# A change to a kernel

A Trainium2 kernel in raw Bass. Each change is traced through the code before it is run; then its result is given, and at the end why.

## The inputs

From the reference program:

~~~python
D_MODEL = 1024
BATCH = 1
SEQ = 512
DEPTH = 1
CHUNK = 64
Q_BLOCK = 128
PLE_DIM = 256
EPS = 1e-6
NEG_INF = -1e30
MLA_HEADS = 8
MLA_Q_RANK = 256
MLA_KV_RANK = 128
MLA_NOPE = 64
MLA_ROPE = 32
MLA_QK = MLA_NOPE + MLA_ROPE
MLA_V = 64
ROPE_THETA = 10000.0
DIFF_HEADS = 4
DIFF_QK = 64
DIFF_V = 2 * DIFF_QK
MIX_WIDTH = MLA_HEADS * MLA_V + DIFF_HEADS * DIFF_V
NUM_BUCKETS = 32
MAX_DISTANCE = 1024
D_FF = 2816
CONV_WIDTH = 3
OFF_Q_LAT = 0
OFF_KV_LAT = OFF_Q_LAT + MLA_Q_RANK
OFF_K_ROPE = OFF_KV_LAT + MLA_KV_RANK
OFF_DIFF_Q = OFF_K_ROPE + MLA_ROPE
OFF_DIFF_K = OFF_DIFF_Q + DIFF_HEADS * 2 * DIFF_QK
OFF_DIFF_V = OFF_DIFF_K + DIFF_HEADS * 2 * DIFF_QK
IN_COLS = OFF_DIFF_V + DIFF_HEADS * DIFF_V
ATT_HEADS = 8
ATT_HEAD_DIM = 128
KV_LATENT = 256
IDX_HEADS = 8
IDX_DIM = 64
TOPK_MAX = 256
ATT_SCALE = ATT_HEAD_DIM ** -0.5
INDEX_SCALE = (IDX_HEADS ** -0.5) * (IDX_DIM ** -0.5)
DN_HEADS = 8
DN_DK = 128
DN_DV = 128
CONV_WIDTH_2 = 4
N_GROUPS = 4
EXPERT_TOPK = 2
def setup_inputs(seed=0):
    out = dict(first_inputs(seed))
    for name, value in second_inputs(seed + 1).items():
        if name != "x":
            out[name + "_2"] = value
    return out
def setup_inputs(seed=0):
    import zlib
    import numpy as np
    out = dict(_drawn_inputs(seed))
    spreads = {}
    factors = {'q_lat_norm_g': 4.518,
     'kv_lat_norm_g': 3.022,
     'mla_q_norm_g': 3.865,
     'mla_k_norm_g': 3.995,
     'lambda_q2': 7.09,
     'conv_b': 4.727,
     'ple_norm_g': 2.765,
     'b_ada_2': 3.912,
     'kv_norm_g_2': 22.82,
     'dn_norm_g_2': 22.091}
    for name, (base, spread) in spreads.items():
        noise = np.random.default_rng([zlib.crc32(name.encode()), seed]).standard_normal(out[name].shape)
        drawn = base * np.exp(spread * noise) if base else spread * noise
        out[name] = jnp.asarray(drawn.astype(out[name].dtype))
    for name, factor in factors.items():
        out[name] = (out[name] * factor).astype(out[name].dtype)
    return out
~~~

## The kernel

This version passes the check below. Parts that the changes do not touch are left out, as marked.

~~~python
import math
from collections import Counter
from contextlib import ExitStack
import numpy as np
import concourse.bass as bass
from concourse import mybir
ALU = mybir.AluOpType
ACT = mybir.ActivationFunctionType
AX = mybir.AxisListType
F32 = mybir.dt.float32
I32 = mybir.dt.int32
P = 128
SEQ, D = 512, 1024
NT, KD = SEQ // P, D // P
# ... lines 15 to 28 left out
CONV2 = 4
GROUPS, PER_GROUP = 4, 8
EXPERTS, EFF = 32, 512
OFF_QATT = 0
OFF_CKV = 1024
OFF_QIDX = OFF_CKV + KV_LAT
OFF_KIDX = OFF_QIDX + IDX_H * IDX_D
OFF_WIDX = OFF_KIDX + IDX_D
OFF_QKV = OFF_WIDX + IDX_H
OFF_AB = OFF_QKV + 3 * 1024
OFF_Z = OFF_AB + 16
OFF_GATE = OFF_Z + 1024
N_IN2 = OFF_GATE + 2048
# ... lines 42 to 55 stand in the diff
        out[name] = (at, n)
        at += n
    return out, at
CONSTS, N_CONST = layout([
    ("ident", 128),
    ("upper", 128), ("upper_strict", 128), ("lower", 128), ("ones", 128), ("iota", 128),
    ("token", NT), ("block_start", BLOCKS + 1), ("key_bias", EXPERTS),
    ("cos", NT * 16), ("sin", NT * 16), ("chunk_mask", 512), ("causal_mask", 512),
    ("level0", 128), ("level0_t", 128), ("levels_t", 6 * 128)])
COLS, N_COLS = layout([
    ("attn_norm_g", KD), ("ffn_norm_g", KD), ("ple_norm_g", KD), ("q_lat_norm_g", 2),
    ("kv_lat_norm_g", 1), ("kv_norm_g_2", 2), ("c_2", KD), ("conv_b", FT), ("b_ada_2", 48),
    ("conv_w", CONV1 * FT), ("conv_w_2", CONV2 * 24)])
# ... lines 69 to 72 left out
def shape_constants():
    c = np.zeros((P, N_CONST), np.float32)
    def put(name, v):
        a, n = CONSTS[name]
        c[:, a:a + n] = np.asarray(v, np.float32).reshape(P, n)
    i, j = np.arange(P)[:, None], np.arange(P)[None, :]
    put("ident", i == j)
    freq = (np.float32(10000.0) ** (-np.arange(16, dtype=np.float32) / np.float32(16))).astype(np.float32)
    ang = np.arange(SEQ, dtype=np.float32)[:, None] * freq
    put("cos", np.cos(ang).reshape(NT, P, 16).transpose(1, 0, 2))
    put("sin", np.sin(ang).reshape(NT, P, 16).transpose(1, 0, 2))
    diag = np.zeros((P, 512), np.float32)
    diag[:, 384:] = np.where(j // CHUNK <= i // CHUNK, 0.0, NEG)
    put("chunk_mask", diag)
    diag[:, 384:] = np.where(j <= i, 0.0, NEG)
    put("causal_mask", diag)
    put("upper", i <= j)
    put("upper_strict", i < j)
    put("lower", i >= j)
    put("ones", np.ones((P, P)))
    put("iota", np.broadcast_to(j, (P, P)))
# ... lines 94 to 101 stand in the diff
    put("level0", level(0))
    put("level0_t", level(0).T)
    put("levels_t", np.concatenate([level(n).T for n in range(1, 7)], axis=1))
    rel = np.arange(640) - 511
    half, exact = BUCKETS // 2, BUCKETS // 4
    n = np.abs(rel)
    big = exact + (np.log(np.maximum(n, 1).astype(np.float32) / np.float32(exact))
                   / np.float32(math.log(MAX_DISTANCE / exact)) * np.float32(half - exact)).astype(np.int32)
    bucket = (rel > 0) * half + np.where(n < exact, n, np.minimum(big, half - 1))
    one_hot = (bucket[None, :] == np.arange(BUCKETS)[:, None]).astype(np.float32)
    return c, one_hot
def build(nc, t, out):
    SC1 = [nc.dram_tensor("relative_bias_lines", (P, DIFF_H, 640), F32, kind="Internal").ap(),
           nc.dram_tensor("x_rows", (SEQ, D), F32, kind="Internal").ap(),
           nc.dram_tensor("expert_rows", (2 * SEQ, D), F32, kind="Internal").ap()]
    bias_line, x_rows, y_rows = SC1
    with ExitStack() as ctx:
        def sem(name):
            return ctx.enter_context(nc.semaphore(name))
        FREE_FLOATS = 53096
        mem = ctx.enter_context(nc.sbuf_tensor("mem", [P, FREE_FLOATS], F32))
        top = [0]
        def place(at, *dims):
            n = int(np.prod(dims))
            assert at + n <= FREE_FLOATS, (at, dims)
            v = mem[:, at:at + n]
            if len(dims) == 2:
                v = v.rearrange("p (a b) -> p a b", a=dims[0])
            if len(dims) == 3:
                v = v.rearrange("p (a b c) -> p a b c", a=dims[0], b=dims[1])
            return v
        def keep(*dims):
            at = top[0]
            top[0] += int(np.prod(dims))
            return place(at, *dims)
# ... lines 137 to 139 left out
        gate_rows = keep(2, D)
# ... lines 141 to 143 left out
        x = keep(NT, D)
        work = top[0]
# ... lines 146 to 149 left out
        def column(name, k=None):
            a, n = COLS[name]
            return col[:, a:a + n] if k is None else col[:, a + k:a + k + 1]
# ... lines 153 to 157 left out
        def tiny(n):
            a = cut["tiny"]
            cut["tiny"] += n
            assert cut["tiny"] <= 640
# ... lines 162 to 179 left out
        SLOT, SLOTS = 4096, 3
        ring = work
        hT = place(ring + SLOTS * SLOT, KD, SEQ)
        A0 = ring + (SLOTS + 1) * SLOT
        def areas(parts):
            at, o = A0, {}
            for name, dims in parts:
                o[name] = place(at, *dims)
                at += int(np.prod(dims))
            assert at <= FREE_FLOATS, (at, FREE_FLOATS)
# ... lines 190 to 194 left out
        heads = place(pT_at, 2, 768)
        square = place(pT_at + 1536, 1024)
        latT = place(pT_at + 2560, 3, SEQ)
        rope_t = S1["s"][:, 0, :].rearrange("p (a b c) -> p a b c", a=4, b=8)
        xn = S1["pT"].rearrange("p a b c -> p (a b c)")[:, 0:2 * D].rearrange("p (a b) -> p a b", a=2)
# ... lines 200 to 204 left out
        staging = place(ring + SLOTS * SLOT, 3, P)
        cond_b = place(A0 + 24192, KD, P)
        flat_s = S1["s"].rearrange("p a b -> p (a b)")
        one_hot, rel_table = flat_s[:, 512:1152], flat_s[:, 1152:1156]
        rel_wide = flat_s[:, 1156:1668].rearrange("p (a b) -> p a b", a=4)
        bias_head = S1["yT"].rearrange("p a b -> p (a b)")[:, 0:4 * 640].rearrange("p (a b) -> p a b", a=4)
        S2 = areas([("act", (FT, SEQ)), ("conv", (2, SEQ)),
                    ("sig", (2, SEQ)), ("tmp", (SEQ,)), ("p", (NT, PLE)), ("pleT", (2, SEQ)), ("xn", (2, D))])
        S3 = areas([("qT", (8, SEQ)), ("q_idx", (4, SEQ)), ("k_idx", (SEQ,)), ("small", (NT, 344)),
                    ("kvT", (2, SEQ)), ("kT", (8, SEQ)), ("v", (NT, D)), ("sel", (3, SEQ)),
                    ("score", (SEQ,)), ("s", (3, SEQ)), ("pT", (1, NT, SEQ))])
        S4 = areas([("yT", (8, SEQ)), ("dnT", (8, SEQ)), ("q", (HG, SEQ)), ("k", (HG, SEQ)), ("v", (HG, SEQ)),
                    ("z", (NT, HG * DH))]
                   + [(n, (HG, P)) for n in ("tmp", "decay", "A", "AT", "qk", "qkT", "k_tail", "k_bg", "v_b",
                                             "X", "XT", "L0", "L1", "u", "wT", "state")]
# ... lines 220 to 227 stand in the diff
            a = at[0]
            at[0] += int(np.prod(dims))
            return place(a, *dims)
        def wide_at(i):
            return place(PLACE_AT[i], KD, EFF)
        def down_at(i):
            return place(PLACE_AT[i], EFF // P, D)
        xg = moe(D)
        xgT = moe(2, KD, P)
        hb = moe(EFF)
# ... lines 238 to 245 stand in the diff
        choice = [moe(NT, 32), moe(NT, 32)]
        rank = moe(NT, 32)
        n_of_e, key, place_of, row_of, past, spare_n, spare_end, jump = (moe(32) for _ in range(8))
        dest_all = moe(2 * NT)
        dest = [dest_all[:, 0:NT], dest_all[:, NT:2 * NT]]
        count, place_in = moe(2 * NT), moe(2 * NT)
        gate_of = [moe(NT), moe(NT)]
        token_key = moe(2, NT)
        r_m1, r_m2, r_t = moe(NT), moe(NT), moe(NT)
        rev = moe(8)
        order_f = moe(EXPERTS + SPARE)
        w_route = place(M0 + 3 * D, KD, 36)
        flat_T = xgT.rearrange("p a b c -> p (a b c)")
        ge = flat_T[:, 0:2 * NT * (BLOCKS + 1)].rearrange("p (a b) -> p a b", a=2 * NT)
        in_block = flat_T[:, 512:512 + 2 * NT * BLOCKS].rearrange("p (a b) -> p a b", a=2 * NT)
        both, wide = (flat_T[:, a:a + NT * 32].rearrange("p (a b) -> p a b", a=NT) for a in (768, 896))
        slot_row, slot_past = flat_T[:, 1024:1024 + BLOCKS], flat_T[:, 1088:1088 + BLOCKS]
        slot_hot = xg.rearrange("p (a b) -> p a b", a=2 * NT)
        pairs_of = place(M0 + 3 * D, EXPERTS, EXPERTS)
        assert BLOCKS == EXPERTS
        ints = ctx.enter_context(nc.sbuf_tensor("ints", [P, 3 * BLOCKS + SPARE + 1], I32))
        slot_token = ints[:, 0:BLOCKS]
        order_i = ints[:, BLOCKS:2 * BLOCKS + SPARE]
        slot_to = ints[:, 2 * BLOCKS + SPARE:3 * BLOCKS + SPARE]
        spare_i = ints[:, 3 * BLOCKS + SPARE:3 * BLOCKS + SPARE + 1]
        banks = [ctx.enter_context(nc.psum_tensor(f"bank{i}", [P, 512], F32)) for i in range(8)]
        dve_full, dve_free = sem("dve_ring_full"), sem("dve_ring_free")
        act_full, act_free = sem("act_ring_full"), sem("act_ring_free")
        loaded = sem("inputs_loaded")
        x_loaded = sem("x_loaded")
        p_loaded = sem("p_loaded")
        ln_loaded = sem("ln_rows_loaded")
        ln2_loaded = sem("ln_rows_2_loaded")
        route_loaded = sem("route_weights_loaded")
        w_full = [sem(f"weights_in_slot{i}") for i in range(SLOTS)]
        w_free = sem("weights_used_early")
        dve_step, act_step, pool_step = sem("dve_step"), sem("act_step"), sem("pool_step")
        var_ready, std_ready = sem("variance_ready"), sem("deviation_ready")
        tp_ready = sem("rows_to_transpose_ready")
        s_ready, e_ready, p_ready = sem("scores_masked"), sem("scores_exp"), sem("probabilities_ready")
        silu_in, silu_out = sem("conv_ready"), sem("silu_ready")
        sig_out, sig_used = sem("gates_ready"), sem("gates_used")
        to_act, from_act = sem("dve_to_act"), sem("act_to_dve")
        to_pe = sem("dve_to_pe")
        to_pool, from_pool = sem("dve_to_pool"), sem("pool_to_pe")
        line_out, bias_in = sem("bias_line_written"), sem("bias_loaded")
        x_spilled = sem("x_rows_written")
        expand_loaded = sem("expansion_weights_loaded")
        items = []
        def w3(ap):
            return ap.rearrange("(k p) n -> p k n", p=P)
        def item(name, *loads):
            items.append((name, loads))
        def slot_view(n, k, width, extra=0):
            return place(ring + (n % SLOTS) * SLOT + extra, k, width)
        def add(name, src, k, width):
            n = len(items)
            item(name, (slot_view(n, k, width), w3(src)))
        W = {k: v[0] if len(v.shape) > 2 or k.startswith("w_") else v for k, v in t.items()}
# ... lines 305 to 312 left out
        for a, n in ff_chunks:
            add("gate", W["w_gate"][:, a:a + n], KD, n)
            add("up", W["w_up"][:, a:a + n], KD, n)
        down_parts = [(0, 8), (8, 8), (16, 6)]
        for c in range(2):
            for k0, nk in down_parts:
                add("down", W["w_down"][k0 * P:(k0 + nk) * P, c * 512:(c + 1) * 512], nk, 512)
        add("ple_proj", W["w_ple_proj"], 2, D)
# ... lines 321 to 323 left out
        n = len(items)
# ... lines 325 to 331 left out
        n = len(items)
# ... lines 333 to 341 left out
        for c in range(2):
            for name, src in (("gate_a", wi2[:, OFF_GATE + c * 512:OFF_GATE + (c + 1) * 512]),
                              ("br_a", W["w_br_att_2"][:, c * 512:(c + 1) * 512]),
                              ("gate_d", wi2[:, OFF_GATE + D + c * 512:OFF_GATE + D + (c + 1) * 512]),
                              ("br_d", W["w_br_dn_2"][:, c * 512:(c + 1) * 512])):
                add(name, src, KD, 512)
        for c in range(2):
            add("out2", W["w_out_2"][:, c * 512:(c + 1) * 512], KD, 512)
        slot_total, slot_need = Counter(), []
        for n, (_, loads) in enumerate(items):
            slot_total[n % SLOTS] += 16 * len(loads)
            slot_need.append(slot_total[n % SLOTS])
        item_done = []
        mark = {}
        units = [(h, q) for h in range(8) for q in range(NT)]
        diff_units = [(h, q) for h in range(DIFF_H) for q in range(NT)]
        def spare_blocks(eng):
            return eng.value_load(spare_i[0:1, 0:1], min_val=0, max_val=SPARE)
        def members(b):
            if b < SINGLES:
                return (b,)
# ... lines 363 to 375 stand in the diff
        mod_written, mod_back = sem("modulation_written"), sem("modulation_by_row")
        place_full = [sem(f"expert_weights_in_place{i}") for i in range(PLACES)]
        gate_full, up_full, silu_done, hb_ready = (sem(n) for n in ("gate_full", "up_full", "silu_done", "hidden"))
        ht_full, ht_taken, y_full = sem("hidden_turned"), sem("hidden_turned_taken"), sem("y_full")
        y0_taken, y1_taken = sem("y_left_taken"), sem("y_right_taken")
        y_stored = [sem(f"y_stored{i}") for i in range(2)]
        y_back = [sem(f"y_gathered{q}") for q in range(NT)]
        x_done, out_stored = sem("x_done"), sem("out_stored")
        tables_ready, experts_known = sem("tables_ready"), sem("experts_known")
        def flat(v):
            return v.rearrange("p a b -> p (a b)")
        def inner_at(v, n):
            return v.to_broadcast([P, v.shape[1], n])
        flat_y = S1["yT"].rearrange("p a b -> p (a b)")
        wq = flat_y[:, 0:1536].rearrange("p (a b) -> p a b", a=2)
        wkv = flat_y[:, 1536:2560].rearrange("p (a b) -> p a b", a=1)
# ... lines 392 to 395 left out
        for name, (a, n) in COLS.items():
            k = 0
            src = t[name]
            src = src.rearrange("a b n -> (a b n)") if len(src.shape) == 3 else src.rearrange("a n -> (a n)")
            src = src.rearrange("(r p) -> r p", p=P)
            while k < n:
                g, r = divmod(a + k, P)
                m = min(n - k, P - r)
                first_loads.append((staging[r:r + m, g, :], src[k:k + m, :]))
                k += m
        for name, (a, n) in ROWS.items():
            first_loads.append((rows(name), spread(name, n)))
        for j in range(2):
            first_loads.append((gate_rows[:, j, :], spread("b_ada_2", D, (2 + 3 * j) * D)))
# ... lines 410 to 413 left out
        def _(pe):
# ... lines 415 to 422 left out
            def full(last, ring_name):
                done[ring_name] += 1
                last.then_inc(dve_full if ring_name == "dve" else act_full, 1)
            def taken(ring_name):
                pe.wait_ge(dve_free if ring_name == "dve" else act_free, done[ring_name])
            def weights(name):
                n = nxt["item"]
                assert items[n][0] == name, (items[n][0], name)
                pe.wait_ge(w_full[n % SLOTS], slot_need[n])
                nxt["item"] += 1
                return [v for v, _ in items[n][1]]
            def used(ring_name=None):
                item_done.append((dve_full, done["dve"]) if ring_name == "dve" else (act_full, done["act"]))
# ... lines 436 to 438 left out
            def product(o, pairs):
                for i, (l, r) in enumerate(pairs):
# ... lines 441 to 452 left out
            def turn(ring_name, sources, width=P):
                b = bank(ring_name)
                for i, s in enumerate(sources):
                    last = pe.transpose(b[0:width, i * P:(i + 1) * P], s, ident)
                full(last, ring_name)
            def turn_x(from_xn):
                for q in range(NT):
                    if from_xn:
                        to_wait(tp_ready)
                        src = xnb[:, q % 2, :]
                    else:
                        src = x[:, q, :]
                    for hf in range(2):
                        turn("dve", [src[:, (4 * hf + k) * P:(4 * hf + k + 1) * P] for k in range(4)])
# ... lines 467 to 505 left out
            def head_turns(G, width):
# ... lines 507 to 509 left out
                src = heads[:, u % 2, 0:G * width].rearrange("p (g d) -> p g d", g=G)
                per = 4
                for a in range(0, G, per):
                    turn("act", [src[:, a + i, :] for i in range(per)], width)
                mark["heads", u] = done["act"]
# ... lines 515 to 532 left out
            def attention(name, qT, kT, K, v_of, out_of, pT, beside=None):
# ... lines 534 to 539 left out
                def turns(n):
                    h, q = units[n]
                    to_wait(p_ready)
                    src = sbuf[:, n % 3, :]
                    turn("act", [src[:, k * P:(k + 1) * P] for k in range(q + 1)])
                    mark[name, "T", n] = done["act"]
                def values(h):
                    b = bank("dve")
                    pe.wait_ge(act_free, mark[name, "T", 4 * h + 3])
# ... lines 549 to 553 left out
                    mark[name, "PV", h] = done["dve"]
# ... lines 555 to 571 left out
            for q in range(NT):
                head_turns2 = head_turns
                for _ in range(2):
# ... lines 575 to 578 left out
                    mark["heads", u] = done["act"]
# ... lines 580 to 588 left out
            def diff_turns(n):
# ... lines 590 to 592 left out
                mark["diff", "T", n] = done["act"]
            def diff_values(n):
                h, q = diff_units[n]
                b = bank("dve")
                pe.wait_ge(act_free, mark["diff", "T", n])
                full(product(b[:, 0:P], [(S1["pT"][:, n % 2, k, 0:P], S1["dv"][:, k, h * P:(h + 1) * P])
                                         for k in range(q + 1)]), "dve")
                mark["diff", "PV", n] = done["dve"]
# ... lines 601 to 616 left out
            mark["attention added"] = done["dve"]
            xnb = S2["xn"]
            turn_x(True)
            for a, n in ff_chunks:
                for name in ("gate", "up"):
# ... lines 622 to 624 left out
            for c in range(2):
                open_banks = []
                for i, (k0, nk) in enumerate(down_parts):
                    w = weights("down")[0]
                    for q in range(NT):
                        if i == 0:
                            n = done["dve"] + q
                            pe.wait_ge(dve_free, n - 3)
                            open_banks.append(banks[n % 4])
# ... lines 634 to 637 left out
                        if i == 2:
                            last.then_inc(dve_full, 1)
                    if i < 2:
                        last.then_inc(w_free, 1)
                        nxt["wfree"] += 1
                        item_done.append((w_free, nxt["wfree"]))
# ... lines 644 to 651 left out
            item_done.append(None)
            at_item = len(item_done) - 1
# ... lines 654 to 663 left out
            item_done[at_item] = (dve_full, done["dve"])
# ... lines 665 to 712 left out
            for g in range(2):
# ... lines 714 to 726 left out
                B = S4
                def some(ring_name, heads_, lhs, rhs):
                    b = bank(ring_name)
                    for i, h in enumerate(heads_):
# ... lines 731 to 739 left out
                for ch in range(NT):
# ... lines 741 to 750 left out
                    mark["AT", g, ch] = done["act"]
                    to_wait(to_pe)
                    for lv in range(6):
                        to_wait(from_pool)
                        turned_at = []
                        for half in HALVES:
# ... lines 757 to 760 left out
                            turned_at.append(done["act"])
                        mark["T", g, ch, lv] = done["act"]
# ... lines 763 to 765 left out
                        for half, at_ in zip(HALVES, turned_at):
                            pe.wait_ge(act_free, at_)
# ... lines 768 to 789 left out
            for c in range(2):
# ... lines 791 to 793 left out
                mark["branch", 2 * c] = done["dve"]
# ... lines 795 to 798 left out
                mark["branch", 2 * c + 1] = done["dve"]
# ... lines 800 to 809 left out
            mark["x normalised"] = nxt[to_pe]
# ... lines 811 to 813 left out
            mark["routed"] = done["dve"]
# ... lines 815 to 825 left out
            full(product(b[:, 0:BLOCKS], [(slot_hot[:, n, :], in_block[:, n, :]) for n in range(2 * NT)]), "dve")
            taken("dve")
            taken("act")
            assert nxt["item"] == len(items) == len(item_done)
# ... lines 830 to 836 left out
            def weights_here(n, kind, view):
                out_ = []
                for m in members(SEQUENCE[n]):
                    i = load_of[n, kind, m]
                    pe.wait_ge(place_full[place_of_load[i]], 16 * turn_of_load[i])
                    out_.append(view(place_of_load[i]))
                return out_
            def expert_product(o, lhs, ws, cols, kk):
                if len(ws) == 1:
                    return product(o, [(lhs[:, k, :], ws[0][:, k, cols]) for k in range(kk)])
                for k in range(kk):
                    for side, w in enumerate(ws):
# ... lines 849 to 852 left out
            def expert_block(n, last=False):
                pe.wait_ge(xt_taken, 2 * n + 2)
                every = slice(0, EFF)
                expert_product(banks[2][:, :], xgT[:, n % 2, :, :], weights_here(n, "gate", wide_at), every, KD)\
                    .then_inc(gate_full, 1)
                expert_product(banks[3][:, :], xgT[:, n % 2, :, :], weights_here(n, "up", wide_at), every, KD)\
# ... lines 859 to 866 left out
                wd = weights_here(n, "down", down_at)
                for half, y_taken in enumerate((y0_taken, y1_taken)):
# ... lines 869 to 873 left out
            for n in range(MAIN):
                expert_block(n, last=(n == MAIN - 1))
            pe.wait_ge(tables_ready, 1)
            with pe.If(spare_blocks(pe) > 0):
                expert_turns(MAIN)
                for n in range(MAIN, BLOCKS):
                    expert_block(n, last=(n == BLOCKS - 1))
        @block.vector
        def _(dve):
            n_of = Counter()
            def V(ins, signal=None):
                signal = dve_step if signal is None else signal
# ... lines 886 to 888 left out
            def take():
                n = n_of["taken"]
                n_of["taken"] += 1
                dve.wait_ge(dve_full, n + 1)
# ... lines 893 to 906 left out
            def norm_heads(dst, src, G, width, gain, sq, signal=None):
                sq = sq[:, 0:G * width].rearrange("p (g d) -> p g d", g=G)
                V(tt(sq, src, src, ALU.mult))
# ... lines 910 to 912 left out
                V(tt(dst, src, inner(stat8[:, 0:G], width), ALU.mult))
                V(tt(dst, dst, over(gain, G), ALU.mult), signal)
            def turned_in(q, gain, shift=None):
                for hf in range(2):
# ... lines 917 to 919 left out
                    if shift is None:
# ... lines 921 to 924 left out
            def norm_x(buf, sq, gain):
# ... lines 926 to 928 left out
                scale_var(stat[:, 0:NT], D, EPS, var_ready)
# ... lines 930 to 954 left out
            norm_x(xn, flat(S1["yT"])[:, 3 * D:4 * D], column("attn_norm_g"))
# ... lines 956 to 991 left out
            def heads_free(u):
                if u >= 2 and ("heads", u - 2) in mark:
                    dve.wait_ge(act_full, mark["heads", u - 2])
# ... lines 995 to 1015 left out
            def attention(name, s, scale, bias_of, put, beside=None):
                def score(n):
                    h, q = units[n]
                    w = (q + 1) * P
                    if n >= 3:
                        dve.wait_ge(act_full, mark[name, "T", n - 3])
                    b = take()
                    V(stt(s[:, n % 3, 0:w], b[:, 0:w], -scale, bias_of(q), ALU.mult, ALU.subtract), dve_free)
# ... lines 1024 to 1032 left out
                for n in range(N + 1):
# ... lines 1034 to 1039 left out
                    if n >= 5 and (n - 5) % 4 == 0:
                        put(take(), (n - 5) // 4)
                put(take(), 7)
# ... lines 1043 to 1047 left out
            for q in range(NT):
                for j, (src, g) in enumerate(((S1["dq"], "diff_q_norm_g"), (S1["dk"], "diff_k_norm_g"))):
                    u = 8 + 2 * q + j
                    heads_free(u)
                    norm_heads(heads[:, j, 0:512].rearrange("p (g d) -> p g d", g=8),
                               src[:, q, :].rearrange("p (g d) -> p g d", g=8), 8, 64, rows(g), square, tp_ready)
# ... lines 1054 to 1056 left out
            def diff_score(n):
                h, q = diff_units[n]
                w = (q + 1) * P
                if n >= 3:
                    dve.wait_ge(act_full, mark["diff", "T", n - 3])
# ... lines 1062 to 1071 left out
            for n, (h, q) in enumerate(diff_units):
# ... lines 1073 to 1093 left out
            def conv(b, dst, taps_, w_col, bias, signal):
                if bias is None:
# ... lines 1096 to 1153 left out
            for q in (1, 2, 3):
# ... lines 1155 to 1162 left out
                for _ in range(TOPK // 8):
# ... lines 1164 to 1171 left out
            B = S4
            for g in range(2):
# ... lines 1174 to 1189 left out
                for part, name in enumerate("qkv"):
                    for i in range(4):
                        if part:
                            before = B["qkv"[part - 1]][:, i, :]
                            dve.wait_ge(silu_out, FT + 12 * g + 4 * (part - 1) + i + 1)
                            sq = flat(B[("tmp", "decay")[i % 2]])
                            V(tt(sq, before, before, ALU.mult), to_pe)
# ... lines 1197 to 1199 left out
                        if part:
                            wait_next(from_act)
                            V(dve.reciprocal(sq, sq))
                            V(stt(before, before, DH ** -0.5 if part == 1 else 1.0, sq, ALU.mult, ALU.mult))
# ... lines 1204 to 1220 left out
                for ch in range(NT):
# ... lines 1222 to 1226 left out
                    dve.wait_ge(act_free, mark["AT", g, ch])
# ... lines 1228 to 1330 left out
            V(stt(key, n_of_e, 32.0, const("key_bias"), ALU.mult, ALU.add))
            V(tt(pairs_of, over(key, EXPERTS), inner(key, EXPERTS), ALU.is_gt))
            V(dve.tensor_reduce(place_of, pairs_of, AX.X, ALU.add))
            V(ts(past, place_of, float(SINGLES), float(HALF), ALU.min, ALU.mult))
            V(stt(row_of, place_of, float(HALF), past, ALU.mult, ALU.add))
            V(ts(past, place_of, float(SINGLES), -float(HALF), ALU.is_ge, ALU.mult))
# ... lines 1337 to 1344 left out
            V(ts(jump, jump, float(P), float(MAIN * P), ALU.mult, ALU.add))
# ... lines 1346 to 1355 left out
            V(tt(ge, over(const("block_start"), N2), inner(dest_all, BLOCKS + 1), ALU.is_le))
            V(dve.tensor_reduce(count, ge[:, :, 1:BLOCKS + 1], AX.X, ALU.add))
            V(tt(in_block, ge[:, :, 0:BLOCKS], ge[:, :, 1:BLOCKS + 1], ALU.subtract))
            for j in range(2):
                o = in_block[:, j * NT:(j + 1) * NT, :]
                V(ts(token_key[:, j, :], const("token"), float(j * SEQ - EMPTY), None, ALU.add))
                V(tt(o, o, inner(token_key[:, j, :], BLOCKS), ALU.mult))
            V(stt(place_in, count, -float(P), dest_all, ALU.mult, ALU.add))
            V(tt(slot_hot, over(const("iota"), N2), inner(place_in, P), ALU.is_equal), to_pe)
            V(tt(pairs_of, over(place_of, EXPERTS), inner(const("iota")[:, 0:EXPERTS], EXPERTS), ALU.is_equal))
            V(tt(pairs_of, pairs_of, over(const("iota")[:, 0:EXPERTS], EXPERTS), ALU.mult))
            V(dve.tensor_reduce(order_f[:, 0:EXPERTS], pairs_of, AX.X, ALU.add))
            o = pairs_of[:, 0:SPARE, :]
            V(tt(o, over(spare_end, SPARE), inner(const("iota")[:, 0:SPARE], EXPERTS), ALU.is_le))
            V(dve.tensor_reduce(order_f[:, EXPERTS:EXPERTS + SPARE], o, AX.X, ALU.add))
            V(ts(order_f, order_f, float(EXPERTS - 1), None, ALU.min))
            V(dve.tensor_copy(order_i, order_f), experts_known)
            V(dve.tensor_copy(spare_i, spare_end[:, EXPERTS - 1:EXPERTS]))
            V(ts(slot_row, take()[:, 0:BLOCKS], float(EMPTY), None, ALU.add), dve_free)
# ... lines 1375 to 1386 left out
            def block_out(n, last=False):
# ... lines 1388 to 1392 left out
                if n >= 2:
                    dve.wait_ge(y_stored[n % 2], 16 * (n // 2))
                for half, y_taken in enumerate((y0_taken, y1_taken)):
                    dve.wait_ge(y_full, 2 * n + half + 1)
                    at_ = slice(half * 512, half * 512 + 512)
                    tt(yb[:, n % 2, at_], banks[5 + half][:, :], gate_rows[:, 1, at_], ALU.mult).then_inc(y_taken, 1)
            dve.wait_ge(mod_back, 16)
            x_in(0)
            for n in range(MAIN):
                block_out(n, last=(n == MAIN - 1))
            dve.wait_ge(tables_ready, 1)
            with dve.If(spare_blocks(dve) > 0):
                x_in(MAIN)
                for n in range(MAIN, BLOCKS):
                    block_out(n, last=(n == BLOCKS - 1))
            dve.wait_ge(ln2_loaded, 32)
            for q in range(NT):
                dve.wait_ge(y_back[q], 16)
                V(stt(tail_y, y_of[:, 2 * q, :], gate_of[0][:, q:q + 1], x[:, q, :], ALU.mult, ALU.add))
                V(stt(x[:, q, :], y_of[:, 2 * q + 1, :], gate_of[1][:, q:q + 1], tail_y, ALU.mult, ALU.add), var_ready)
                if q:
                    normalised(q - 1, ln_rows[:, 0, :], ln_rows[:, 1, :], x_done)
            normalised(NT - 1, ln_rows[:, 0, :], ln_rows[:, 1, :], x_done)
        @block.scalar
        def _(act):
            n_of = Counter()
            def C(ins, signal=None):
                signal = act_step if signal is None else signal
                ins.then_inc(signal, 1)
                n_of[signal] += 1
                act.wait_ge(signal, n_of[signal])
            def take():
                n = n_of["taken"]
# ... lines 1426 to 1431 left out
            def root(s):
                wait_next(var_ready)
                C(act.activation(s, s, ACT.Sqrt), std_ready)
            def spread_of(q, junk):
                wait_next(var_ready)
                mean, dev = stat[:, q:q + 1], stat[:, 4 + q:5 + q]
                C(act.activation(junk, x[:, q, :], ACT.Copy, scale=-1.0 / D, accum_out=mean))
                C(act.activation(junk, x[:, q, :], ACT.Square, bias=mean, accum_out=dev))
                C(act.activation(dev, dev, ACT.Sqrt, bias=ln_eps_col, scale=1.0 / D), std_ready)
            def copy_out(dst, src):
                C(act.activation(dst, src, ACT.Copy), act_free)
            act.wait_ge(loaded, 16 * n_loads)
            wait_next(to_act)
            C(act.activation(lam[:, 0:2], lam[:, 0:2], ACT.Exp))
            C(act.activation(a_neg, rows("a_log_2"), ACT.Exp))
            act.wait_ge(dve_free, 3)
            C(act.activation(cond, column("c_2"), ACT.Silu), from_act)
# ... lines 1449 to 1459 left out
            def attention(name, s, pT):
                nbuf = pT.shape[1]
                def exp(n):
# ... lines 1463 to 1465 left out
                    C(act.activation(v, v, ACT.Exp, bias=neg_max[:, n % 4:n % 4 + 1], scale=-1.0,
                                     accum_out=row_sum[:, n % 4:n % 4 + 1]), e_ready)
                def turned(n):
                    h, q = units[n]
                    if h >= nbuf and q == 0:
                        act.wait_ge(dve_full, mark[name, "PV", h - nbuf])
# ... lines 1472 to 1485 left out
            for n in range(len(diff_units) + 1):
                if n < len(diff_units):
                    w = (diff_units[n][1] + 1) * P
                    for m in range(2):
# ... lines 1490 to 1492 left out
                        C(act.activation(v, v, ACT.Exp, bias=neg_max[:, j:j + 1], scale=-1.0,
                                         accum_out=row_sum[:, j:j + 1]), e_ready)
                if n >= 1:
                    q = diff_units[n - 1][1]
                    if n >= 3:
                        act.wait_ge(dve_full, mark["diff", "PV", n - 3])
# ... lines 1499 to 1504 left out
            for m in range(FT):
                wait_next(silu_in)
                C(act.activation(S2["act"][:, m, :], S2["conv"][:, m % 2, :], ACT.Silu), silu_out)
            root(stat[:, 0:NT])
            for i in range(8):
                if i >= 2:
                    act.wait_ge(sig_used, i - 1)
                C(act.activation(S2["sig"][:, i % 2, :], take()[:, :], ACT.Sigmoid), act_free)
                C(act.activation(stat8[:, 15:16], eps_col, ACT.Copy), sig_out)
# ... lines 1514 to 1519 left out
            C(act.activation(beta, sm[:, :, 336:344], ACT.Sigmoid))
            au = sm[:, :, 264:272]
            C(act.activation(au, au, ACT.Exp, scale=-1.0))
            C(act.activation(au, au, ACT.Ln, bias=const("ones")[:, 0:1]), from_act)
            wait_next(to_act)
            C(act.activation(eg, eg, ACT.Exp), from_act)
# ... lines 1526 to 1533 left out
            B = S4
            for g in range(2):
                for part, name in enumerate("qkv"):
                    for i in range(4):
                        if part:
                            C(act.activation(flat(B[("tmp", "decay")[i % 2]]), take()[:, :], ACT.Sqrt,
                                             bias=eps_col), act_free)
                            C(act.activation(stat8[:, 15:16], eps_col, ACT.Copy), from_act)
                        wait_next(silu_in)
                        C(act.activation(B[name][:, i, :], B[name][:, i, :], ACT.Silu), silu_out)
                for q in range(NT):
                    C(act.activation(B["z"][:, q, :], take()[:, :], ACT.Silu), act_free)
# ... lines 1546 to 1549 left out
                def decays(ch):
                    wait_next(to_act)
                    C(act.activation(tail, tail, ACT.Exp))
                    C(act.activation(g_last[ch % 2], g_last[ch % 2], ACT.Exp))
                    C(act.activation(B["decay"], B["decay"], ACT.Exp), from_act)
# ... lines 1555 to 1574 left out
            for c in range(2):
                for part in range(2):
                    for m in range(4):
                        j = 2 * c + part
                        if j:
                            act.wait_ge(dve_free, mark["branch", j - 1] - 3 + m)
                        C(act.activation(S5["sig"][:, m, :], take()[:, :], ACT.Sigmoid), act_free)
                        C(act.activation(stat8[:, 15:16], eps_col, ACT.Copy), sig_out)
            for q in range(NT):
                spread_of(q, ln1_junk)
            wait_next(to_act)
            C(act.activation(e_tmp[:, :, 0:4], e_tmp[:, :, 0:4], ACT.Exp), from_act)
            wait_next(to_act)
            C(act.activation(r_m2, r_m2, ACT.Exp), from_act)
            def expert_block(n):
                b = SEQUENCE[n]
                act.wait_ge(gate_full, n + 1)
                act.activation(hb, banks[2][:, :], ACT.Silu).then_inc(silu_done, 1)
                act.wait_ge(ht_full, n + 1)
                act.activation(hbT.rearrange("p a b -> p (a b)"), banks[4][:, :], ACT.Copy).then_inc(ht_taken, 1)
                if n == MAIN - 1:
                    act.wait_ge(x_back, 16)
                    for q in range(NT):
                        C(act.activation(x[:, q, :], x[:, q, :], ACT.Copy, scale=2.0 ** 0.25))
            for n in range(MAIN):
                expert_block(n)
            act.wait_ge(tables_ready, 1)
            with act.If(spare_blocks(act) > 0):
                for n in range(MAIN, BLOCKS):
                    expert_block(n)
            for q in range(NT):
                spread_of(q, yb[:, 1, :])
        @block.gpsimd
        def _(pool):
            n_of = Counter()
            pool.wait_ge(dve_free, 3 + 2 * NT + 2 * DIFF_H)
            pool.dma_start(bias_line, bias_head).then_inc(line_out, 16)
            pool.wait_ge(line_out, 16)
            pool.wait_ge(dve_full, mark["mla", "PV", 7])
            for h in range(DIFF_H):
                src = bass.AP(tensor=bias_line.tensor, offset=h * 640 + 127,
                              ap=[[DIFF_H * 640 - 1, P], [1, 512]])
                pool.dma_start(diff_bias[:, h, :], src).then_inc(bias_in, 16)
            pool.wait_ge(dve_free, mark["attention added"])
# ... lines 1619 to 1623 left out
            for g in range(2):
                for ch in range(NT):
                    pool.wait_ge(act_free, mark["AT", g, ch])
                    for lv in range(6):
                        if lv >= 2:
                            pool.wait_ge(act_full, mark["T", g, ch, lv - 2])
                        mask = const("levels_t", 6)[:, lv, :][:, None, :].to_broadcast([P, HG, P])
                        pool.tensor_tensor(S4[f"L{lv % 2}"], S4["AT"], mask, ALU.mult).then_inc(from_pool, 1)
            pool.wait_ge(dve_full, mark["branch", 0])
            for j, name in enumerate(("ln_g_2", "ln_b_2")):
                src = bass.AP(tensor=t[name].tensor, offset=0, ap=[[0, P], [1, D]])
                pool.dma_start(ln1_rows[:, j, :], src).then_inc(ln_loaded, 16)
            pool.wait_ge(to_pe, mark["x normalised"])
# ... lines 1637 to 1639 left out
            pool.dma_start(x_rows.rearrange("(q p) n -> p q n", p=P), x).then_inc(x_spilled, 16)
            def gather(n):
                if n:
                    pool.wait_ge(xt_full, 2 * n)
                pool.indirect_dma_start(out=xg, out_offset=None, in_=x_rows,
                                        in_offset=bass.IndirectOffsetOnAxis(ap=slot_token[:, SEQUENCE[n]:SEQUENCE[n] + 1], axis=0),
                                        bounds_check=SEQ - 1, oob_is_err=False)\
                    .then_inc(x_gathered, 16)
            def scatter(n):
                pool.wait_ge(y0_taken, n + 1)
                pool.wait_ge(y1_taken, n + 1)
                pool.indirect_dma_start(out=y_rows, in_=yb[:, n % 2, :], in_offset=None,
                                        out_offset=bass.IndirectOffsetOnAxis(ap=slot_to[:, SEQUENCE[n]:SEQUENCE[n] + 1], axis=0),
                                        bounds_check=2 * SEQ - 1, oob_is_err=False).then_inc(y_stored[n % 2], 16)
            pool.wait_ge(x_spilled, 16)
            pool.wait_ge(tables_ready, 1)
            gather(0)
            for n in range(MAIN):
                if n + 1 < MAIN:
                    gather(n + 1)
                scatter(n)
            with pool.If(spare_blocks(pool) > 0):
                gather(MAIN)
                for n in range(MAIN, BLOCKS):
                    if n + 1 < BLOCKS:
                        gather(n + 1)
                    scatter(n)
# ... lines 1667 to 1673 stand in the diff
        @block.sync
        def _(sp):
            for dst, src in first_loads:
                sp.dma_start(dst, src).then_inc(loaded, 16)
            sp.dma_start(x, t["x"][0].rearrange("(q p) n -> p q n", p=P)).then_inc(x_loaded, 16)
            for n, (_, loads) in enumerate(items):
                if n == 4:
                    sp.wait_ge(line_out, 16)
                    sp.dma_start(wq, w3(W["w_uq"])).then_inc(expand_loaded, 16)
                    sp.dma_start(wkv, w3(W["w_ukv"])).then_inc(expand_loaded, 16)
                if n >= SLOTS:
                    sp.wait_ge(*item_done[n - SLOTS])
# ... lines 1686 to 1707 stand in the diff
                dst = down_at(at_) if kind == "down" else wide_at(at_)
                sp.dma_start(dst, src.rearrange("e (p k) n -> p (e k) n", p=P)).then_inc(place_full[at_], 16)
            for i in range(n_main):
                load(i)
            sp.wait_ge(y_full, 2 * (MAIN - 1))
            sp.dma_start(x, x_rows.rearrange("(q p) n -> p q n", p=P)).then_inc(x_back, 16)
            for j, name in enumerate(("ln_g_2", "ln_b_2")):
                src = bass.AP(tensor=t[name].tensor, offset=D, ap=[[0, P], [1, D]])
                sp.dma_start(ln_rows[:, j, :], src).then_inc(ln2_loaded, 16)
            sp.wait_ge(tables_ready, 1)
            with sp.If(spare_blocks(sp) > 0):
                for i in range(n_main, len(moe_loads)):
                    load(i)
            for q in range(NT):
                sp.wait_ge(x_done, q + 1)
                sp.dma_start(out[0, q * P:(q + 1) * P, :], x[:, q, :]).then_inc(out_stored, 16)
            sp.wait_ge(out_stored, 16 * NT)
# ... lines 1725 to 1732 left out
def program(nc, inputs):
    arrays, t = {}, {}
    consts = dict(zip(_CONST_NAMES, shape_constants()))
    for name in (*_CONST_NAMES, *_NAMES):
        a = np.ascontiguousarray(consts[name] if name in consts else inputs[name])
        arrays[f"in_{name}"] = a
        t[name] = nc.dram_tensor(f"in_{name}", a.shape, F32, kind="ExternalInput").ap()
    out = nc.dram_tensor("out", (1, SEQ, D), F32, kind="ExternalOutput").ap()
# ... lines 1741 to 1749 left out
~~~

## The check

Each version is built for the chip and then run in the instruction-level simulator with its race detector on. The run must end, and the outputs must be finite and agree with the reference within bounds. A version can fail by a data race, a semaphore race, a deadlock, NaN or inf, wrong values, a read of memory that it has not written, or a refusal by the build. The simulator fills memory that was never written with NaN and refuses most reads of bytes that still belong to an earlier tile. The race detector takes semaphore waits and drains, with what follows from them, as order. Queue order serves between TensorE's matmuls and transposes, except in the row-tile case below; on another engine it does not order a compute instruction's write after an earlier compute instruction's read, whatever the distance. It also counts as data races, when nothing orders them, two engines on one PSUM bank and 32-partition quadrant, reads included; two matmuls from different row tiles of one tiling mode into one bank and quadrant; and two Pool instructions in which different Q7 cores both read or both write the same 16 partitions, the cores being counted from each operand's start partition. A wait on an engine's compute instruction covers its earlier compute instructions. Most reads of SBUF or PSUM bytes last written under another tensor's name are refused, padding included.

## Change 1, to the kernel above

~~~diff
--- before.py
+++ after.py
@@ -42,14 +42,15 @@
 HG = 4
 HALVES = ((0, 1), (2, 3))
 BIG = -3e38
-FIXED = 3
-SINGLES, TWINS, SPARE = 8, 12, 12
+FIXED = 2
+SINGLES, TWINS, SPARE = 6, 13, 13
 MAIN = SINGLES + TWINS
 BLOCKS = MAIN + SPARE
 HALF = P // 2
 EMPTY = 4096
-SEQUENCE = [0, BLOCKS - SPARE - 1] + [b for i in range(1, SINGLES) for b in (i, SINGLES + i - 1)]
-SEQUENCE += [b for b in range(BLOCKS) if b not in SEQUENCE]
+ORDER_OF_KINDS = "STTSTSTSTSTTSTTTTTT"
+SEQUENCE = [(SINGLES if kind == "T" else 0) + ORDER_OF_KINDS[:i].count(kind) for i, kind in enumerate(ORDER_OF_KINDS)]
+SEQUENCE += range(MAIN, BLOCKS)
 def layout(parts):
     at, out = 0, {}
     for name, n in parts:
@@ -94,8 +95,7 @@
     put("token", i + P * np.arange(NT)[None, :])
     put("block_start", np.broadcast_to(P * np.arange(BLOCKS + 1)[None, :], (P, BLOCKS + 1)))
     e = np.arange(EXPERTS)
-    first = np.where(e == 0, 2.0 ** 20, np.where(e < FIXED, -e * 2.0 ** 20, 0.0))
-    put("key_bias", np.broadcast_to((first - e)[None, :], (P, EXPERTS)))
+    put("key_bias", np.broadcast_to((np.maximum(FIXED - e, 0) * 2.0 ** 20 - e)[None, :], (P, EXPERTS)))
     def level(n):
         b = 1 << n
         return (i // (2 * b) == j // (2 * b)) & ((i // b) % 2 == 1) & ((j // b) % 2 == 0)
@@ -220,8 +220,8 @@
                    + [("result", (2, HG, P))])
         result, result_sq = S4["result"][:, 0, :, :], S4["result"][:, 1, :, :]
         S5 = areas([("yT", (8, SEQ)), ("dnT", (8, SEQ)), ("sig", (4, SEQ)), ("mg", (8, SEQ)), ("tmp", (SEQ,))])
-        PLACES, SPARE_PLACES = 10, 6
-        PLACE_AT = [work + i * SLOT for i in (8, 4, 5, 2, 0, 1, 6, 7, 3)] + [work - NT * D]
+        PLACES, SPARE_AT = 10, (0, 3, 6, 7, 8, 9)
+        PLACE_AT = [work - NT * D if i is None else work + i * SLOT for i in (8, 4, 5, 2, 0, None, 6, 7, 3, 1)]
         M0 = work + (PLACES - 1) * SLOT
         at = [M0]
         def moe(*dims):
@@ -238,8 +238,8 @@
         hbT = moe(EFF // P, P)
         yb = place(CONSTS["chunk_mask"][0], 2, D)
         ln1_rows, ln1_junk = yb, xg
-        y_of = place(PLACE_AT[6], 2 * NT, D)
-        ln_rows, tail_y = place(PLACE_AT[8], 2, D), place(PLACE_AT[8] + 2 * D, D)
+        y_of = place(PLACE_AT[1], 2 * NT, D)
+        ln_rows, tail_y = place(PLACE_AT[4], 2, D), place(PLACE_AT[4] + 2 * D, D)
         logit = moe(NT, 36)
         g_hot, e_in, e_tmp = moe(NT, 4), moe(NT, 8), moe(NT, 8)
         hot = [moe(NT, 8), moe(NT, 8)]
@@ -363,13 +363,31 @@
             if b < MAIN:
                 return (SINGLES + 2 * (b - SINGLES), SINGLES + 2 * (b - SINGLES) + 1)
             return (EXPERTS + b - MAIN,)
-        FIXED_AT = {0: 0, EXPERTS - 2: 1, EXPERTS - 1: 2}
-        moe_loads = [(n, kind, m) for n in range(BLOCKS) for kind in ("gate", "up", "down")
-                     for m in members(SEQUENCE[n])]
-        load_of = {key_: i for i, key_ in enumerate(moe_loads)}
-        n_main = sum(n < MAIN for n, _, _ in moe_loads)
-        place_of_load = [i % PLACES if i < n_main else (i - n_main) % SPARE_PLACES for i in range(len(moe_loads))]
-        turn_of_load = [place_of_load[:i + 1].count(place_of_load[i]) for i in range(len(moe_loads))]
+        uses = [(n, kind, m) for n in range(BLOCKS) for kind in ("gate", "up", "down") for m in members(SEQUENCE[n])]
+        early = [u for u in uses if u[2] < FIXED]
+        main_uses = [u for u in uses if u[0] < MAIN]
+        moe_loads = early + [u for u in main_uses if u not in early]
+        n_main = len(moe_loads)
+        moe_loads += uses[n_main:]
+        load_of = {u: i for i, u in enumerate(moe_loads)}
+        place_of_load, load_after, holds = [], [], [None] * PLACES
+        free_places = list(range(PLACES))
+        released = iter(main_uses)
+        for i, u in enumerate(moe_loads[:n_main]):
+            if not free_places:
+                free_places.append(place_of_load[load_of[next(released)]])
+            at_ = free_places.pop(0)
+            load_after.append(holds[at_])
+            place_of_load.append(at_)
+            holds[at_] = i
+        for i in range(n_main, len(moe_loads)):
+            at_ = SPARE_AT[(i - n_main) % len(SPARE_AT)]
+            load_after.append(holds[at_])
+            place_of_load.append(at_)
+            holds[at_] = i
+        assert all(b is None or moe_loads[b][0] < moe_loads[i][0] or moe_loads[b][0] == moe_loads[i][0]
+                   and moe_loads[b][1] == "gate" != moe_loads[i][1] for i, b in enumerate(load_after))
+        turn_of_load = [place_of_load[:i + 1].count(at_) for i, at_ in enumerate(place_of_load)]
         xt_full, xt_taken, x_scaled = sem("x_turned"), sem("x_turned_taken"), sem("x_scaled")
         x_gathered = sem("x_gathered")
         x_back = sem("x_rows_read_back")
@@ -1667,7 +1685,7 @@
                 for s in range(2):
                     pool.wait_ge(y_stored[s], 16 * (BLOCKS // 2))
             for s in range(2):
-                pool.wait_ge(y_stored[s], 16 * (MAIN // 2))
+                pool.wait_ge(y_stored[s], 16 * ((MAIN + 1 - s) // 2))
             for q in range(NT):
                 pool.dma_start(y_of[:, 2 * q:2 * q + 2, :],
                                y_rows.rearrange("(j q p) n -> q p j n", j=2, p=P)[q]).then_inc(y_back[q], 16)
@@ -1686,22 +1704,23 @@
                 for dst, src in loads:
                     sp.dma_start(dst, src).then_inc(w_full[n % SLOTS], 16)
             place_free = [(dve_full, mark["branch", 0]), (dve_full, mark["branch", 2]), (dve_full, mark["branch", 3]),
-                          item_done[len(items) - 3], item_done[len(items) - 2], item_done[len(items) - 1],
+                          item_done[len(items) - 3], item_done[len(items) - 2], (x_spilled, 16),
                           (to_pe, mark["x normalised"]), (to_pe, mark["x normalised"]), (dve_full, mark["routed"]),
-                          (x_spilled, 16)]
+                          item_done[len(items) - 1]]
             def load(i):
                 at_ = place_of_load[i]
-                if i < PLACES:
-                    sp.wait_ge(*place_free[i])
+                if load_after[i] is None:
+                    sp.wait_ge(*place_free[at_])
+                    if PLACE_AT[at_] == work - NT * D:
+                        sp.wait_ge(dve_full, mark["routed"])
                 else:
-                    before = max(j for j in range(i) if place_of_load[j] == at_)
-                    n_, kind_, _ = moe_loads[before]
+                    n_, kind_, _ = moe_loads[load_after[i]]
                     used_ = {"gate": (gate_full, n_ + 1), "up": (up_full, n_ + 1), "down": (y_full, 2 * n_ + 2)}[kind_]
                     sp.wait_ge(*used_)
                 _, kind, m = moe_loads[i]
                 w = t[{"gate": "w_gate_2", "up": "w_up_2", "down": "w_down_2"}[kind]][0]
-                if m in FIXED_AT:
-                    src = w[FIXED_AT[m]:FIXED_AT[m] + 1, :, :]
+                if m < FIXED:
+                    src = w[m:m + 1, :, :]
                 else:
                     sp.wait_ge(experts_known, 1)
                     src = w[bass.ds(sp.value_load(order_i[0:1, m:m + 1], min_val=0, max_val=EXPERTS - 1), 1), :, :]
~~~

### Trace

**Step 1. Inventory.**
- Constants: FIXED 3→2; SINGLES, TWINS, SPARE 8,12,12→6,13,13; MAIN 20→19; SEQUENCE built from a string.
- key_bias: new bias for experts 0 and 1.
- Places: `SPARE_AT` replaces i % 6; `PLACE_AT` moves the x area to place 5 and work+SLOT to place 9.
- `y_of` at place 1, `ln_rows`/`tail_y` at place 4.
- Load scheduling: fixed experts first, then places in release order.
- Final `y_stored` waits for an odd MAIN.
- `place_free`: entries 5 and 9 exchanged, with an added `routed` wait for the x area.
- `load`: prior holder from `load_after`; fixed source is w[m].

**Step 2. Shapes.** The string has 19 letters, S at 0,3,5,7,9,12 (six) and thirteen T. SEQUENCE = 0,6,7,1,8,2,9,3,10,4,11,12,5,13,...,18, then 19..31. Each block appears once. BLOCKS = 19+13 = 32, so `assert BLOCKS == EXPERTS` holds. Members: six singles plus 26 twin members = 32. Spares use order entries 32..44, and `order_f` has 45.

**Step 3. Space.** `order_f` grows by one float. Its `place` assertion depends on `work`, whose parts (ROWS and others) are left out, so that total cannot be formed. `ints` goes from 109 to 110 words: 440 bytes. `mem` is 53096·4 = 212384; the sum is 212824, against about 208 KiB as the Trainium skill's SBUF page gives for usable space. With 32-byte rounding both 436 and 440 become 448, still inside. Other SBUF tensors, if any, are not printed.

**Step 4. Ranks.** Are experts 0 and 1 always at places 0 and 1? Bias 0 is 2^21, bias 1 is 2^20 − 1, bias e is −e. The count term is at most 512·32 = 16384, so key 0 > key 1 > the rest, all integers below 2^24. Ties break by −e. `is_gt` counts larger keys, giving ranks 0 and 1, which matches `src = w[m:m + 1, :, :]`.
Row starts: place 5 gives 5·64 + 5·64 = 640; place 6 gives 384 + 384 = 768 = 6·128; place 31 gives 1984 + 384 = 2368, the second half of block 18. Spares begin at MAIN·P = 2432.

**Step 5. Are 13 spares enough?** There are 1024 pairs. At worst experts 0 and 1 are empty and four singles remain. Fifteen experts of 65 give 11 overflowing twins. Four singles at 129 (516) leave 508, seven more twins, again 11. The `max_val=SPARE` bound holds.

**Step 6. Placement by hand.** Main uses by index: n0 0-2, n1 3-8, n2 9-14, n3 15-17, n4 18-23, ..., n17 84-89, n18 90-95. Early loads 0..5 (expert 0 gate/up/down, expert 1 gate/up/down) take places 0..5. Loads 6..9 (uses 3..6) take 6..9. Load i ≥ 10 takes the place of use i−10: load 10 (use 7) place 0, load 11 place 1, load 12 place 2, load 13 place 6, load 17 (use 14) place 0, load 18 (use 18) the place of use 8 = 1, load 25 the place of use 15 = 3, load 27 the place of use 17 = 5. For loads 10..17 the distance in uses is 7, afterwards 10. Both exceed a block's six uses, so the released use is always in an earlier block and the new assertion passes.
Is a place taken before its owner is consumed? `sp.wait_ge(*used_)` names gate_full n+1, up_full n+1 or y_full 2n+2 of exactly that prior holder. Load 25 waits for gate_full 4, sequence index 3, as needed.

**Step 7. Deadlock.** Load i waits on a use whose own load has a smaller index and whose block precedes the one being loaded. Every weight of the awaited block and of earlier blocks must already be issued: for load 12 (n2 gate) the wait is y_full 2, block 0 only; for load 17 (n2 down) it is block 1 down, loads 6..11 issued; for load 27 it is y_full 8, n3 down, whose loads are 3..5 and whose predecessors are issued. No cycle. The two waits of load 5 need only the spill and the routing product, neither of which needs a later `load` in the printed lines.

**Step 8. The x area, now place 5.** Load 5 writes x before `experts_known`, earlier than formerly. Who still reads x? The Pool spill is closed by `(x_spilled, 16)`. PE transposes of x precede `mark["routed"]`, closed by `sp.wait_ge(dve_full, mark["routed"])`. ACT and DVE normalisation precede `to_pe`, which the spill waits for. The printed routing operations use xg, xgT, hb, hbT and small areas, none in x. The lines between routing and tables are partly left out; no printed one reads x.
The tail rewrites x after `sp.wait_ge(y_full, 2 * (MAIN - 1))` = 36, blocks 0..17. Place 5 is held by uses 17,27,...,87; 87 is in n17, so it is finished.

**Step 9. The tail's other reuse.** `ln_rows` sits at place 4, last use 86, also n17: closed by the same wait. Block 18 uses places 6,7,8,9,0,3. `y_of` takes 8192 floats from work+4·SLOT, places 1 and 2, last uses 88 and 89, and is written after all stores. `SPARE_AT` = 0,3,6,7,8,9 touches none of places 1, 2, 4, 5. The first spare load goes to place 0, held by use 94 (n18 down), and waits for y_full 38. Spare reuse is six loads apart, two blocks.

**Step 10. Place 9 and ring release.** Place 9 is work+SLOT, the area of old place 5, and carries the same `item_done[len(items) - 1]`. Places 3 and 4 keep their pairs. Slot 3 (place 8) keeps `routed`. The index in `place_free[at_]` equals i for the first ten loads.

**Step 11. Odd MAIN.** Stores: parity 0 has n=0,2,...,18, ten; parity 1 nine. `(MAIN + 1 - s) // 2` gives 10 and 9. In the spare branch n=19 waits y_stored[1] ≥ 144, nine stores (1..17), correct; the end is 16 each. `gather(19)` waits xt_full ≥ 38, two per block. ACT's junk in yb[:,1,:] follows `var_ready`, which follows `y_back` and so every store. `place_full` thresholds count per place in issue order, and a later DMA on that place starts only after the previous use, so no wait is met by a foreign increment.

**Step 12. Weighing.** No fault was found in the printed lines. The riskiest new access is load 5 into x before `experts_known`; it is closed by x_spilled plus `sp.wait_ge(dve_full, mark["routed"])`. What remains is a hidden x reader or the one-float growth against the `place` limit. The forecast is that the version passes.

Verdict before the run: it passes the check (chance of passing: 87 in 100).

### Result

The version failed with a data race.

~~~text
RaceCondition: Single-core race (core 0)
READ(mem) without proper synchronization with prior op WRITE(mem) which is Activation instruction #716, but this READ is only synchronized with Activation instructions through #715.
Prior Instruction I-13962 : ACT Activation wait:S[x_rows_read_back]>=16 out=[dt.float32@mem_set+6981:[[53096, 128], [1, 1024]]] in=[dt.float32@mem_set+6981:[[53096, 128], [1, 1024]], 0, 1.189207115002721, 0] func=ActivationFunctionType.Copy  update:S[act_step]++1
Current Instruction I-11818 : DVE TensorScalarPtr wait:S[y_gathered0]>=16 out=[dt.float32@mem_set+13125:[[53096, 128], [1, 1024]]] in=[dt.float32@mem_set+27461:[[53096, 128], [1, 1024]], dt.float32@mem_set+52989:[[53096, 128], [1, 1]], dt.float32@mem_set+6981:[[53096, 128], [1, 1024]]] op0=AluOpType.mult reverse0=False op1=AluOpType.add reverse1=False apply_transpose=False is_tensor_scalar_addr=False is_scalar_tensor_tensor=True is_tensor_tensor_scan=False negate_second_output=False  update:S[dve_step]++1
~~~

## Trying a fix

ACT #716, `x_rows_read_back` >= 16, scales `x[:, 0, :]` (6981); the DVE `stt` into `tail_y` (13125) reads it after `y_gathered0` >= 16. That wait leads through scatter 18, `y_full` and `ht_taken` only to the `hbT` copy, #715. The scalings then follow, incrementing only `act_step`. Later `silu_done` or `ht_taken` increments exist only in the spare branch. The former `key_bias` forced experts 1 and 2 to the last ranks, in twins, where over 64 rows needs a spare. The new `key_bias` puts 0 and 1 first, so likely this run needs none and the borrowed order is gone. The repair must order all four scalings before the DVE tail in either branch; `x_scaled`, already declared, does that. No printed tail access outside `x` shares the slip.

~~~diff
--- before.py
+++ after.py
@@ -1425,4 +1425,5 @@
                     block_out(n, last=(n == BLOCKS - 1))
             dve.wait_ge(ln2_loaded, 32)
+            dve.wait_ge(x_scaled, NT)
             for q in range(NT):
                 dve.wait_ge(y_back[q], 16)
@@ -1614,5 +1615,5 @@
                     act.wait_ge(x_back, 16)
                     for q in range(NT):
-                        C(act.activation(x[:, q, :], x[:, q, :], ACT.Copy, scale=2.0 ** 0.25))
+                        C(act.activation(x[:, q, :], x[:, q, :], ACT.Copy, scale=2.0 ** 0.25), x_scaled)
             for n in range(MAIN):
                 expert_block(n)
~~~

The four scalings raise `x_scaled` to 4, and `C` still waits after each one. DVE waits for `NT` before its first tail read, so all four quarters are ordered whether or not spares run. The scalings depend on `x_back` and main blocks only, so no cycle arises, and no space is added. Remaining risks are a use of `x_scaled` or `act_step` in left-out lines and another order that the spare branch had supplied; both look small. Chance of passing: 90 in 100.

The patched version failed with a data race.

~~~text
RaceCondition: Single-core race (core 0)
READ(mem) without proper synchronization with prior op WRITE(mem) which is Activation instruction #716, but this READ is only synchronized with Activation instructions through #715.
Prior Instruction I-13963 : ACT Activation wait:S[x_rows_read_back]>=16 out=[dt.float32@mem_set+6981:[[53096, 128], [1, 1024]]] in=[dt.float32@mem_set+6981:[[53096, 128], [1, 1024]], 0, 1.189207115002721, 0] func=ActivationFunctionType.Copy  update:S[x_scaled]++1
[cut]
~~~

### A second try, on top of the first

The first cause was right, the patch fell short: it took `x_scaled` as unused because no printed line uses it. The new message names the same write, ACT #716, now raising `x_scaled`, and a read again ordered only through #715. Its reader is cut. The printed reads of `x` after #716 outside ACT start in the DVE tail, or follow it through `x_done`, so `dve.wait_ge(x_scaled, NT)` most likely passed without the four ACT increments. With only those, a count of 4 would cover #716. A left-out line thus likely also increments `x_scaled`, as its declaration beside `xt_full` and `xt_taken` suggests, and it reached 4 earlier. The repair has to supply a count owned by the four scalings: a new semaphore, raised by them and awaited before the tail, with `x_scaled` left alone.

~~~diff
--- before.py
+++ after.py
@@ -392,4 +392,5 @@
         x_gathered = sem("x_gathered")
         x_back = sem("x_rows_read_back")
+        residual_ready = sem("residual_ready")
         mod_written, mod_back = sem("modulation_written"), sem("modulation_by_row")
         place_full = [sem(f"expert_weights_in_place{i}") for i in range(PLACES)]
@@ -1425,5 +1426,5 @@
                     block_out(n, last=(n == BLOCKS - 1))
             dve.wait_ge(ln2_loaded, 32)
-            dve.wait_ge(x_scaled, NT)
+            dve.wait_ge(residual_ready, NT)
             for q in range(NT):
                 dve.wait_ge(y_back[q], 16)
@@ -1615,5 +1616,5 @@
                     act.wait_ge(x_back, 16)
                     for q in range(NT):
-                        C(act.activation(x[:, q, :], x[:, q, :], ACT.Copy, scale=2.0 ** 0.25), x_scaled)
+                        C(act.activation(x[:, q, :], x[:, q, :], ACT.Copy, scale=2.0 ** 0.25), residual_ready)
             for n in range(MAIN):
                 expert_block(n)
~~~

`residual_ready` starts at zero and only the four scalings raise it, so a count of 4 proves #716 to #719 finished before any DVE tail read, in both branches. ACT waits on its own counts 1 to 4 as before. One more semaphore is needed, and no memory. The remaining risk is a different reader behind the cut, or another order lost with the spare branch; the printed lines show neither. Chance of passing: 86 in 100.

The patched version passed the check.

The pass confirms that a count raised by the four scalings alone, awaited before the tail, is enough; the patched version was not run on a chip. By the printed code it is a cure in both branches. `NT` is awaited at once, and `q + 1` inside the loop would also order each quarter. The first try's sentences that `x_scaled` orders all four quarters were false, as the run of that patch shows. Foreign increments of `x_scaled`, and a run without spares, remain guesses at what is not printed.

## Why change 1 failed

A read on another engine needs a wait that covers the buffer's last writer, directly or through a chain of waits. Before the change, the ACT signals of a spare block, issued after the scaling, probably supplied that order by accident. The Trainium skill's architecture page calls unsynchronised access by independent engines a real hazard. A chip could therefore add unscaled `x`; whether its timing would allow that was not tried.

The trace in hindsight. Step 8 stopped too early. It quoted `sp.wait_ge(y_full, 2 * (MAIN - 1))` and closed the rewrite of `x` there, although that wait orders only the reload against earlier users. It never followed `x_back` to ACT's scaling and on to DVE's read. Step 11 followed `var_ready` and `y_back` for ACT's junk write, but asked nothing in the other direction.

Steps 2, 4 and 5 checked that the new block counts and key fit their bounds. None walked the tail with `spare_blocks(...)` equal to zero, though the change decides which experts overflow. Listing ACT's last signals that DVE waits for would have shown the gap. Step 12 then wrongly forecast a pass and left as open only a hidden reader of `x` or the `place` limit, while the unordered write and read of `x` both stood in printed lines.

The first try added its own habit to avoid: it rested on a declared semaphore whose uses could stand in left-out lines, and called that risk small. The patched version's fresh `residual_ready` needs no such assumption.

To carry over. When a change alters block counts or priorities and so may empty a runtime branch, walk the code after that branch with it skipped, and require each read of a rewritten buffer to be ordered after its last writer, by a wait or an explicit drain that covers it directly or through a chain.
